# A change to a kernel

A Trainium2 kernel in Tile. Each change is traced through the code before it is run; then its result is given, and at the end why.

## The inputs

From the reference program:

~~~python
D_MODEL = 1024
BATCH = 1
SEQ = 256
DEPTH = 2
GRID_W = 64
CTX_LEN = 256
EPS = 1e-6
N_MOD = 6
SSD_HEADS = 16
SSD_HEAD_DIM = 64
SSD_INNER = SSD_HEADS * SSD_HEAD_DIM
SSD_GROUPS = 4
SSD_STATE = 128
SSD_CONV = 5
SSD_CHUNK = 128
SSD_BC = SSD_GROUPS * SSD_STATE
SSD_CONV_DIM = SSD_INNER + 2 * SSD_BC
SSD_STATE_COLS = SSD_CONV_DIM + 2 * SSD_HEADS
CF_CH = 1024
CF_KERNEL = 31
AB_IN = SSD_INNER + SSD_STATE_COLS + 2 * CF_CH
AB_OUT = SSD_INNER + CF_CH
HG_HEADS = 8
HG_DK = 128
HG_DV = D_MODEL // HG_HEADS
HG_KEY = HG_HEADS * HG_DK
HG_VAL = HG_HEADS * HG_DV
HG_CHUNK = 64
HG_IN = HG_KEY + 2 * HG_VAL + 2 * HG_KEY
N_EXPERTS = 16
N_EXPERT_GROUPS = 4
EXPERTS_PER_GROUP = N_EXPERTS // N_EXPERT_GROUPS
TOP_K = 2
D_EXPERT = 512
N_EVEN = (DEPTH + 1) // 2
N_ODD = DEPTH // 2
kernel_name = "hybrid_ssd_conformer_hgrn2_moe_dit"
~~~

The reference program's inputs, by name, type and shape:

~~~text
x: float32 [1, 256, 1024]
c: float32 [1, 1024]
ctx: float32 [1, 256, 1024]
c_ctx: float32 [1024]
mod_w: float32 [2, 1024, 6144]
mod_b: float32 [2, 6144]
norm_mix_g: float32 [2, 1024]
norm_ffn_g: float32 [2, 1024]
router_w: float32 [1024, 16]
router_b: float32 [16]
moe_w_gate: float32 [2, 16, 1024, 512]
moe_w_up: float32 [2, 16, 1024, 512]
moe_w_down: float32 [2, 16, 512, 1024]
ab_w_in: float32 [1, 1024, 5152]
ssd_conv_w: float32 [1, 5, 2048]
ssd_conv_b: float32 [1, 2048]
ssd_dt_bias: float32 [1, 2, 16]
ssd_a_log: float32 [1, 2, 16]
ssd_d: float32 [1, 16]
ssd_norm_g: float32 [1, 1024]
cf_dw_w: float32 [1, 31, 1024]
cf_dw_b: float32 [1, 1024]
cf_ln_g: float32 [1, 1024]
cf_ln_b: float32 [1, 1024]
ab_w_out: float32 [1, 2048, 1024]
hg_w_in: float32 [1, 1024, 5120]
hg_lb: float32 [2, 1024]
hg_norm_g: float32 [1, 128]
hg_w_out: float32 [1, 1024, 1024]
final_norm_g: float32 [1024]
~~~

## The kernel

This version passes the check below. Parts that the changes do not touch are left out, as marked.

~~~python
from contextlib import ExitStack
import concourse.bass as bass
# ... lines 3 to 8 stand in the diff
ALU = mybir.AluOpType
AX = mybir.AxisListType
PSUM = bass.MemoryType.PSUM
DRAM = bass.MemoryType.DRAM
D = 1024
# ... lines 14 to 17 left out
def bc(ap, shape):
    return ap.to_broadcast(shape)
class Stream:
# ... lines 21 to 24 left out
        self.tiles = {}
        self.loaded = 0
        self.rings = []
    def add(self, key, *src):
        self.index[key] = len(self.plan)
        self.plan.append((key, src))
    def ring(self, pool, depth, name, last=None):
        self.rings.append({"pool": pool, "depth": depth, "name": name, "used": 0,
                           "end": len(self.plan) if last is None else self.index[last] + 1})
        self.fill()
    def fill(self):
# ... lines 36 to 52 left out
    def done(self, key):
        self.tiles.pop(key)[1]["used"] -= 1
        self.fill()
def build(tc, I, out, dbg=None, stop=None, marks=None):
    nc = tc.nc
    ctx = ExitStack()
    def mark(label):
        if marks is not None:
            marks.append((label, int(nc.get_next_instruction_name()[2:])))
    PE, DV, SC, GP, SY = nc.tensor, nc.vector, nc.scalar, nc.gpsimd, nc.sync
    dbg = dbg or {}
    def dump(name, ap):
        if name in dbg:
            GP.dma_start(dbg[name], ap)
    def mm(o, l, r, start=True, stop=True):
        PE.matmul(o, l, r, start=start, stop=stop, skip_group_check=True)
    const = ctx.enter_context(tc.tile_pool(name="const", bufs=1))
    ringp = ctx.enter_context(tc.tile_pool(name="ringp", bufs=1))
    wp = ctx.enter_context(tc.tile_pool(name="wp", bufs=2))
    dram = ctx.enter_context(tc.tile_pool(name="dram", bufs=1, space=DRAM))
    ps = ctx.enter_context(tc.tile_pool(name="ps", bufs=1, space=PSUM))
    ctx.enter_context(tc.manual_schedule())
    NPS = [4, 2]
    def ps_acc():
# ... lines 77 to 84 stand in the diff
    w_in = I["ab_w_in"][0]
    w_out = I["ab_w_out"][0]
    hw_in = I["hg_w_in"][0]
    hw_out = I["hg_w_out"][0]
    def plan_mod(l, b):
        for kh in range(2):
            S.add(("mod", l, b, kh), rows(I["mod_w"][l], 512 * kh, 4, 512 * b, 512))
# ... lines 92 to 103 left out
    for b in (0, 2, 1, 3):
        plan_mod(0, b)
    CV_AT = {1: 0, 4: 1, 6: 2}
    def plan_cvg(i):
        S.add(("cvg", i), rows(w_in, 0, 8, CV0 + 128 * i, 128), rows(w_in, 0, 8, CG0 + 128 * i, 128))
    for i in range(8):
        S.add(("xbc", i), rows(w_in, 0, 8, XBC0 + 256 * ((i + 4) % 8), 256))
# ... lines 111 to 123 stand in the diff
        for hf in range(2):
# ... lines 125 to 132 stand in the diff
                for j in (2 * hb, 2 * hb + 1):
                    S.add(("hq", j), rows(hw_in, 0, 8, 256 * j, 256))
            else:
                for kh in range(2):
                    S.add(("hb", b, kh), rows(hw_in, 512 * kh, 4, 512 * b, 512))
    for b in (2, 3):
        for kh in range(2):
            S.add(("hb", b, kh), rows(hw_in, 512 * kh, 4, 512 * b, 512))
    for hf in range(2):
# ... lines 142 to 145 left out
    tmpc = stt.enter_context(tc.tile_pool(name="tmpc", bufs=1, side="right"))
# ... lines 147 to 149 left out
    xld = []
    for t in range(4):
        x = tmpc.tile([128, D], F32, name=f"xld{t}")
        SC.dma_start(x, (I["ctx"] if t < 2 else I["x"])[0, 128 * (t % 2):128 * (t % 2) + 128, :])
        xld.append(x)
# ... lines 155 to 173 left out
    GP.iota(jp, pattern=[[1, 128]], base=0, channel_multiplier=-1)
# ... lines 175 to 195 left out
    dskip = bcast_load("dskip", I["ssd_d"][0], 16)
# ... lines 197 to 202 left out
        DV.tensor_scalar(t, jp, 0.0, None, op0=op)
        return t
    ident = mask("ident", ALU.is_equal)
    mU = mask("mU", ALU.is_ge)
    mL = mask("mL", ALU.is_le)
    mSU = mask("mSU", ALU.is_gt)
    mSL = mask("mSL", ALU.is_lt)
# ... lines 210 to 228 left out
    def par(name, i=0, n=1):
        o = where[name] + i
        return pcolf[:, o:o + n]
    modc = [const.tile([128, 48, 2], F32, name=f"modc{l}") for l in range(2)]
    def mod_block(l, b):
        acc = ps_acc()
        for kh in range(2):
            w = S.get(("mod", l, b, kh))
            for k in range(4):
                mm(acc[32 * k:32 * k + 32], sT[:, 4 * kh + k, :], w[:, k, :], kh == 0, kh == 1)
            S.done(("mod", l, b, kh))
        sb = wp.tile([128, 512], F32, name="modsb", tag="tmp", bufs=2)
        SC.activation(sb, acc, AF.Copy)
        def fin():
            p = ps_tr()
            for c in range(4):
                mm(p[:, 2 * c:2 * c + 2], sb[:, 128 * c:128 * c + 128], qsel)
            DV.tensor_tensor(modc[l][:, 4 * b:4 * b + 4, :], p[:, 0:8].rearrange("p (c i) -> p c i", i=2),
                             bc(par("mod_b", 48 * l + 4 * b, 4)[:, :, None], [128, 4, 2]), op=ALU.add)
        return fin
    A1 = [const.tile([128, 8, 2], F32, name=f"A1{l}") for l in range(2)]
    A4 = [const.tile([128, 8, 2], F32, name=f"A4{l}") for l in range(2)]
    def mod_gain(dst, l, v, gname, k0=0, n=8):
# ... lines 252 to 254 left out
        for hf in range(2):
# ... lines 256 to 260 left out
    wsrc = [ctx.enter_context(tc.tile_pool(name="wbase", bufs=1))]
    npiece = [0]
    def prep(w, scale=None, eng=None):
# ... lines 264 to 266 left out
        hi = pool.tile([128, 1024], F32R, name="wh", tag="wh", bufs=2)
        lo = pool.tile([128, 1024], F32R, name="wl", tag="wl", bufs=2)
# ... lines 269 to 279 left out
    class Pieces:
# ... lines 281 to 286 left out
        def get(self, i):
# ... lines 288 to 292 left out
            return self.got.pop(i)
    def piece(key, i, last, **kw):
        def f():
            w = S.get(key)
            if w.shape[1] == 8:
                v = w[:, :, 128 * i:128 * i + 128]
            else:
                v = w[:, 2 * i:2 * i + 2, :]
            r = prep(v, **{k: (x() if k == "eng" else x) for k, x in kw.items()})
            if last:
                S.done(key)
            return r
        f.key = key
        return f
    mark("norm")
    stack_m = ExitStack()
    mid = stack_m.enter_context(tc.tile_pool(name="mid", bufs=1))
    stack_ea = ExitStack()
# ... lines 311 to 317 stand in the diff
        SC.activation(r, r, AF.Sqrt)
        DV.reciprocal(r, r)
# ... lines 320 to 326 stand in the diff
    xT0 = []
    def transposed(src, k):
        p = ps_tr()
        for t in range(4):
            PE.transpose(p[:, 128 * t:128 * t + 128], src[t](k), ident)
        return p
    for k in range(8):
        p = transposed([lambda k, x=x: x[:, 128 * k:128 * k + 128] for x in xld], k)
        x = cc(name="xT0")
        SC.activation(x, p, AF.Copy)
        xT0.append(x)
    def to_channels(p, k, gain, shift, hi, lo, perm=False):
        tmp = wp.tile([128, 512], F32, name="tmp", tag="tmp", bufs=2)
        SC.activation(tmp[:, 0:256], p[:, 0:256], AF.Identity, scale=gain[:, k, 1:2], bias=shift[:, k, 1:2])
        if perm:
            SC.activation(tmp[:, 256:512].rearrange("p (c r) -> p r c", r=4),
                          p[:, 256:512].rearrange("p (r c) -> p r c", r=4),
                          AF.Identity, scale=gain[:, k, 0:1], bias=shift[:, k, 0:1])
        else:
            SC.activation(tmp[:, 256:512], p[:, 256:512], AF.Identity, scale=gain[:, k, 0:1], bias=shift[:, k, 0:1])
        DV.tensor_copy(hi[:, k], tmp)
        DV.tensor_tensor(lo[:, k], tmp, hi[:, k].bitcast(F32), op=ALU.subtract)
    hpool = tc.tile_pool(name="ea", bufs=1, side="right")
# ... lines 350 to 357 left out
    eap = stack_ea.enter_context(hpool)
    hh = eap.tile([128, 8, 512], F32R, name="hh")
    hl = eap.tile([128, 8, 512], F32R, name="hl")
    for hf in range(2):
# ... lines 362 to 388 left out
    def merged(a, b):
        ta, tb = sum(x[0] for x in a), sum(x[0] for x in b)
        r, i, j, ca, cb = [], 0, 0, 0.0, 0.0
        while i < len(a) or j < len(b):
# ... lines 393 to 396 left out
            else:
                cb += b[j][0]
                r.append(b[j])
                j += 1
        return r
    def cm_gemm(acc, w, hh, hl, n=512, c0=0):
        h, l = w
        for k in range(8):
            mm(acc[:, 0:n], h[:, k], hh[:, k, c0:c0 + n], k == 0, False)
            mm(acc[:, 0:n], h[:, k], hl[:, k, c0:c0 + n], False, False)
        for k in range(8):
            mm(acc[:, 0:n], l[:, k], hh[:, k, c0:c0 + n], False, k == 7)
    UL = 602
    NU = 2
    co = [None] * 8
    def rows79(t, o):
        a = t[:, o:o + 64]
        return bass.AP(tensor=a.tensor, offset=a.offset, ap=[list(a.ap[0]), [79, 4], [1, 64]])
    def cf_evac(i, av, ag):
        while bgq and bgq[0][1] <= i - NU:
            run_bg()
        u = eap.tile([128, UL], F32, name="u", tag="u", bufs=NU)
        GP.memset(u, 0.0)
        sg = eap.tile([128, 512], F32, name="sg", tag="sg", bufs=2)
        SC.activation(sg, ag, AF.Sigmoid)
        DV.tensor_tensor(u[:, 15:271], av[:, 0:256], sg[:, 0:256], op=ALU.mult)
# ... lines 423 to 440 stand in the diff
    later = []
    def run_later():
        for f in later:
            f()
        later.clear()
    def cm_parts(P, n, hh, hl, done):
        def f():
            acc = ps_acc()
            cm_gemm(acc, P.get(n), hh, hl)
# ... lines 450 to 455 stand in the diff
            PA["v"] = acc
        def ga(acc):
            cf_evac(i, PA.pop("v"), acc)
        return cm_parts(P, n, hh, hl, va) + cm_parts(P, n + 1, hh, hl, ga)
    st1 = ExitStack()
    e1 = st1.enter_context(tc.tile_pool(name="e1", bufs=1))
# ... lines 462 to 468 stand in the diff
    def conv5(i, acc):
        x = xin[i % 2]
        SC.activation(x[:, 2:258], acc[:, 0:256], AF.Copy)
        SC.activation(x[:, 260:516], acc[:, 256:512], AF.Copy)
        a = e1.tile([128, 516], F32, name="xa", tag="xa", bufs=2)
        DV.tensor_scalar(a[:, 0:514], x[:, 0:514], par("sc_w", i), par("sc_b", i), op0=ALU.mult, op1=ALU.add)
        for k in range(1, 5):
            DV.scalar_tensor_tensor(a[:, 0:514], x[:, k:k + 514], par("sc_w", 16 * k + i), a[:, 0:514],
                                    op0=ALU.mult, op1=ALU.add)
        a2 = a.rearrange("p (s c) -> p s c", s=2)[:, :, 0:256]
        if i < 8:
# ... lines 480 to 486 stand in the diff
            for q in range(4):
                SC.activation(T[q][:, g, :], a2[:, q // 2, 128 * (q % 2):128 * (q % 2) + 128], AF.Silu)
            src = [BT[q][:, g, :] for q in range(4)]
            dst = [Bk[q][:, g, :] for q in range(4)]
        def fin():
            if i >= 12:
                return
            p = ps_tr()
            for q in range(4):
                PE.transpose(p[:, 128 * q:128 * q + 128], src[q], ident)
            for q in range(4):
                SC.activation(dst[q], p[:, 128 * q:128 * q + 128], AF.Copy)
        return fin
    wdz = e1.tile([128, 8, 128], F32, name="wdz")
    GP.memset(wdz, 0.0)
    GP.tensor_copy(wdz[:, :, 0:32], wdt)
    lst = [lambda: prep(wdz)]
    for i in range(8):
        lst += [piece(("xbc", i), 0, False), piece(("xbc", i), 1, True)]
        if i in CV_AT:
            lst += [piece(("cvg", CV_AT[i]), 0, False), piece(("cvg", CV_AT[i]), 1, True)]
    P = Pieces(lst)
    dtT = e1.tile([32, 512], F32, name="dtT")
    def dt_task():
        acc = ps_acc()
# ... lines 512 to 517 left out
    for i in range(8):
# ... lines 519 to 521 left out
        if i in CV_AT:
            tasks += cvg_tasks(CV_AT[i], P, n)
            n += 2
    run_tasks(tasks, 0.6)
    p = ps_tr()
    for t in range(4):
        PE.transpose(p[:, 32 * t:32 * t + 32], dtT[:, 128 * t:128 * t + 128], ident[0:32, 0:32])
# ... lines 529 to 533 left out
    run_later()
    DV.scalar_tensor_tensor(e, xdt, -1.0, xdt, op0=ALU.mult, op1=ALU.max)
    SC.activation(e, e, AF.Exp, scale=-1.0)
    DV.tensor_scalar(mx, xdt, 0.0, None, op0=ALU.max)
    DV.tensor_scalar(zz, e, 2.0, None, op0=ALU.add)
    DV.reciprocal(zz, zz)
    DV.tensor_tensor(zz, zz, e, op=ALU.mult)
    DV.tensor_tensor(z2, zz, zz, op=ALU.mult)
    DV.tensor_scalar(rr, z2, 1.0 / 17, None, op0=ALU.mult)
# ... lines 543 to 550 stand in the diff
    for d in range(2):
        p = ps_tr()
        r = la[:, d].rearrange("p t h -> p (t h)")
# ... lines 554 to 565 stand in the diff
    stack_s = ExitStack()
    sp = stack_s.enter_context(tc.tile_pool(name="sp", bufs=1))
    def stile(name, shape, bufs=1, dt=F32):
        return sp.tile(list(shape), dt, name=name, tag=name, bufs=bufs)
    def heads(x):
        return x.rearrange("p c (b q) -> p (c b) q", q=64)
    def hb(x, d, t, h0=0, n=16):
        return bc(x[:, d, t, h0:h0 + n][:, :, None], [128, n, 64])
    def state_tasks(d, t, Sin, Sout):
        r = []
        for hf in range(2):
            xe = {}
# ... lines 578 to 585 stand in the diff
                    G = 2 * hf + g
                    mm(acc[:, 256 * g:256 * g + 256], Bk[t][:, G, :], xe[g].rearrange("p h q -> p (h q)"))
                o = Sout()[:, 512 * hf:512 * hf + 512]
                if Sin is None:
                    SC.activation(o, acc, AF.Copy)
                else:
                    o3 = o.rearrange("p (h q) -> p h q", q=64)
                    GP.tensor_tensor(o3, Sin()[:, 512 * hf:512 * hf + 512].rearrange("p (h q) -> p h q", q=64),
                                     hb(dec, d, t, 8 * hf, 8), op=ALU.mult)
                    DV.tensor_tensor(o, o, acc, op=ALU.add)
            r += [(0.0, pre), (0.9, f)]
        return r
    SS = {}
    def Sx(name):
        def f():
            if name not in SS:
                SS[name] = stile("S", [128, D], 4)
            return SS[name]
        return f
    TY, CB = {}, {}
    def cb_task(t):
        def f():
            pcb = ps_acc()
            for g in range(4):
                mm(pcb[:, 128 * g:128 * g + 128], BT[t][:, g, :], CT[t][:, g, :])
            CB[t] = []
            for d in range(2):
                c = stile(f"cb{d}", [128, 4, 128])
                DV.tensor_tensor(c, pcb.rearrange("p (g l) -> p g l", g=4),
# ... lines 615 to 708 stand in the diff
            lst += [piece(("cvg", f[1]), 0, False), piece(("cvg", f[1]), 1, True)]
    P = Pieces(lst)
    fill = []
    n = 0
    for f in FILL:
        if f[0] == "cvg":
# ... lines 715 to 721 stand in the diff
    mark("z")
    sto_ = ExitStack()
    og = sto_.enter_context(tc.tile_pool(name="og", bufs=1))
    oh = [og.tile([128, 512], F32R, name=f"oh{c}") for c in range(8)]
    ol = [og.tile([128, 512], F32R, name=f"ol{c}") for c in range(8)]
    pss = ps_y()
    P = Pieces([piece(("z", i), 0, True) for i in range(8)])
    def z_task(i):
        def f():
            acc = ps_acc()
            cm_gemm(acc, P.get(i), hh, hl)
            run_later()
# ... lines 734 to 744 stand in the diff
                later2.append(lambda: [mm(pss[:, t:t + 1], yq[:, 128 * t:128 * t + 128], ones[:, 0:1],
                                          i == 0 and t == 0, i == 7) for t in range(4)])
            later.append(fin)
        return (5.5, f)
    later2 = []
    for i in range(8):
        us, f = z_task(i)
        f()
        while len(later2) > 1:
            later2.pop(0)()
        bg(us, 1.0)
    run_later()
    while later2:
        later2.pop(0)()
    rso = const.tile([128, 4], F32, name="rso")
    DV.tensor_scalar(rso, pss[:, 0:4], 1.0 / D, EPS, op0=ALU.mult, op1=ALU.add)
# ... lines 761 to 767 left out
    xp = ctx.enter_context(tc.tile_pool(name="xp", bufs=1, side="right"))
    X = xp.tile([128, 4, D], F32, name="X")
# ... lines 770 to 772 left out
    op_ = stack_o.enter_context(tc.tile_pool(name="op", bufs=1, side="right"))
    def ch_sum(src, sq=False):
# ... lines 775 to 796 left out
        SC.activation(mus, mu, AF.Copy, scale=1.0 / D)
# ... lines 798 to 829 left out
    for part in (0, 1):
        lst = []
        for hf in range(2):
# ... lines 833 to 836 left out
        P = Pieces(lst)
        o_h, o_l = ((oh, ol), (fh, fl_))[part]
        for hf in range(2):
            accs = tm_gemm(P, 4 * hf, lambda k, t: (o_h[k][:, 128 * t:128 * t + 128], o_l[k][:, 128 * t:128 * t + 128]), 4)
            for t in range(4):
                sl = slice(512 * hf, 512 * hf + 512)
                m = m2r[1 if t < 2 else 0]
                tmp = op_.tile([128, 512], F32, name="otmp", tag="otmp", bufs=2)
# ... lines 845 to 859 left out
    GP.iota(iot, pattern=[[1, 128]], base=0, channel_multiplier=0, allow_small_or_imprecise_dtypes=True)
    tokf = const.tile([128, 4], F32, name="tokf")
    GP.iota(tokf, pattern=[[128, 4]], base=0, channel_multiplier=1, allow_small_or_imprecise_dtypes=True)
# ... lines 863 to 865 left out
        DV.scalar_tensor_tensor(tmp, Xt, r, gain, op0=ALU.mult, op1=ALU.mult)
        DV.tensor_tensor(dst, tmp, shift, op=ALU.add)
    def moe(l, X, streams):
        nt = len(streams)
        T = 128 * nt
        CAP = 96 if nt == 4 else 64
# ... lines 872 to 877 left out
        def mt(name, shape, bufs=1, dt=F32):
            return mp.tile(list(shape), dt, name=name, tag=name, bufs=bufs)
        st2 = ExitStack()
        rp = st2.enter_context(tc.tile_pool(name=f"rp{l}", bufs=1))
# ... lines 882 to 888 left out
        for t in range(nt):
            sq = rp.tile([128, D], F32, name="sq", tag="sq", bufs=2)
            ss = rp.tile([128, 1], F32, name="ss", tag="ss", bufs=2)
# ... lines 892 to 910 left out
        wsrc.append(st3.enter_context(tc.tile_pool(name=f"mw{l}", bufs=1)))
# ... lines 912 to 932 left out
        og = first_max(gs, 4, "og")
# ... lines 934 to 938 left out
        DV.tensor_tensor(f4(ms), f4(sel), og4, op=ALU.mult)
        DV.tensor_tensor(ms, ms, ogb, op=ALU.add)
# ... lines 941 to 953 left out
        DV.tensor_tensor(oo, o1, o2, op=ALU.add)
# ... lines 955 to 1006 left out
        XT = {}
        def stage_b(e):
            hi, lo = mt("xh", [128, 8, CAP], 2, F32R), mt("xl", [128, 8, CAP], 2, F32R)
# ... lines 1010 to 1019 left out
        def gemm3(acc, lhs, P, i0, k0, nk, last):
            for j in range(nk // 2):
                wh, wl = P.get(i0 + j)
                for q in range(2):
                    k = k0 + 2 * j + q
                    a, b = lhs(k)
                    mm(acc[0:CAP], a, wh[:, q], k == 0, False)
                    mm(acc[0:CAP], a, wl[:, q], False, False)
                    mm(acc[0:CAP], b, wh[:, q], False, k == last)
        lst = []
        def pieces_of(*keys):
            for key in keys:
                for i in range(2):
                    lst.append(piece(key, i, i == 1, eng=lambda n=len(lst): GP if n % 4 == 3 else DV))
# ... lines 1034 to 1038 left out
        P = Pieces(lst)
        n = 0
        AG, HT = {}, {}
        def stage_d(e):
            ag, au = AG.pop(e)
            s = mt("sg", [CAP, 512], 2)
            SC.activation(s, ag[0:CAP], AF.Silu)
            DV.tensor_tensor(s, s, au[0:CAP], op=ALU.mult)
            return s
        def stage_t(e, s):
            p = ps_tr()
            for c in range(4):
                PE.transpose(p[:, CAP * c:CAP * c + CAP], s[:, 128 * c:128 * c + 128], ident[0:CAP, 0:CAP])
            hi, lo = mt("ah", [128, 4, CAP], 2, F32R), mt("al", [128, 4, CAP], 2, F32R)
            v = p[:, 0:4 * CAP].rearrange("p (c l) -> p c l", c=4)
            SC.activation(hi, v, AF.Copy)
# ... lines 1055 to 1067 stand in the diff
        stage_b(0)
        sprev = None
        for e in range(NEXP):
            hi, lo = XT.pop(e)
            ag, au = ps_acc(), ps_acc()
            gemm3(ag, lambda k: (hi[:, k], lo[:, k]), P, n, 0, 8, 7)
# ... lines 1074 to 1076 left out
            gemm3(au, lambda k: (hi[:, k], lo[:, k]), P, n, 0, 8, 7)
# ... lines 1078 to 1090 left out
        wsrc.pop()
        mark(f"comb{l}")
        sto = ExitStack()
        ov = sto.enter_context(tc.tile_pool(name=f"ov{l}", bufs=1))
        most = nc.values_load(cnti[0:1, 0:1], min_val=0, max_val=T)
        with tc.If(most > CAP):
            rvD = dram.tile([128, nt * 3, 16], F32, name=f"rvD{l}")
            SY.dma_start(rvD[:, :, :], rv.rearrange("p t i e -> p (t i) e"))
            with tc.For_i(0, NEXP, 1) as e:
# ... lines 1100 to 1106 left out
                for b in range(1, NB):
                    DV.tensor_scalar(col[:, :, 0], col[:, :, 0], -float(CAP), None, op0=ALU.add)
                    ir, ig = slots(lambda t, i: col[:, t, i:i + 1] if isinstance(i, int) else col[:, t, i])
                    gather(xg[0], ig)
                    xT = ov.tile([128, 8, CAP], F32, name="oxT")
                    for hf in range(2):
                        p = ps_tr()
                        for c in range(4):
                            k = 4 * hf + c
                            PE.transpose(p[:, CAP * c:CAP * c + CAP], xg[0][:, 128 * k:128 * k + 128], ident[0:CAP, 0:CAP])
                        SC.activation(xT[:, 4 * hf:4 * hf + 4], p[:, 0:4 * CAP].rearrange("p (c l) -> p c l", c=4), AF.Copy)
                    gu = []
                    for w in ("moe_w_gate", "moe_w_up"):
                        acc = ps_acc()
                        for kh in range(2):
                            wt_ = weights(w, 512 * kh, 4, 0, 512)
                            for k in range(4):
                                mm(acc[0:CAP], xT[:, 4 * kh + k], wt_[:, k], kh == 0 and k == 0, kh == 1 and k == 3)
                        gu.append(acc)
                    s_ = ov.tile([CAP, 512], F32, name="os")
                    SC.activation(s_, gu[0][0:CAP], AF.Silu)
                    DV.tensor_tensor(s_, s_, gu[1][0:CAP], op=ALU.mult)
                    p = ps_tr()
                    for c in range(4):
# ... lines 1131 to 1144 stand in the diff
        m5 = {}
        for i in sorted(set(streams)):
            m5[i] = fp.tile([128, D], F32, name=f"m5{i}")
            row_bcast(m5[i], lambda c, i=i: modc[l][:, 40 + c, i:i + 1])
        for t in range(nt):
            yt = fp.tile([128, 2, D], F32, name="yt", tag="yt", bufs=nt)
# ... lines 1151 to 1154 left out
            DV.tensor_tensor(X[:, t], X[:, t], yt[:, 0], op=ALU.add)
        st.close()
    iot_desc = const.tile([128, 16], F32, name="iot_desc")
    GP.iota(iot_desc, pattern=[[-1, 16]], base=32, channel_multiplier=0, allow_small_or_imprecise_dtypes=True)
    moe(0, X, [1, 1, 0, 0])
    dump("Xmoe0", X)
    if stop == "moe0":
# ... lines 1162 to 1174 stand in the diff
    lbc = const.tile([128, 5, 8], F32, name="lbc")
    h0, h1 = par("hg_lb", 0, 8), par("hg_lb", 8, 8)
    DV.tensor_tensor(lbc[:, 0], h0, h1, op=ALU.max)
    DV.tensor_tensor(lbc[:, 1], h0, lbc[:, 0], op=ALU.subtract)
    DV.tensor_tensor(lbc[:, 2], h1, lbc[:, 0], op=ALU.subtract)
    SC.activation(lbc[:, 1:3], lbc[:, 1:3], AF.Exp)
# ... lines 1181 to 1185 left out
    DV.tensor_tensor(lbc[:, 2], lbc[:, 3], lbc[:, 1], op=ALU.subtract)
# ... lines 1187 to 1189 left out
    def ht(name, shape, bufs=1, dt=F32):
        return hp.tile(list(shape), dt, name=name, tag=name, bufs=bufs)
# ... lines 1192 to 1197 left out
    for d in range(2):
        m = ht(f"mc{d}", [128, 128])
        DV.tensor_tensor(m, (mU, mL)[d], bd, op=ALU.mult)
        mC.append(m)
        m = ht(f"me{d}", [128, 128])
        DV.tensor_tensor(m, (mSL, mSU)[d], bd, op=ALU.mult)
        mE.append(m)
    mG = []
    for d in range(2):
        m = ht(f"mg{d}", [128, 132])
        for c in range(2):
            i = 64 * c + (31, 32)[d]
            DV.tensor_copy(m[:, 128 + c:129 + c], mC[d][:, i:i + 1])
            DV.tensor_scalar(m[:, 64 * c:64 * c + 64], mC[d][:, 64 * c:64 * c + 64], mC[d][:, i:i + 1], None,
                             op0=ALU.subtract)
            DV.tensor_copy(m[:, 130 + c:131 + c], bd[:, 64 * c:64 * c + 1])
        mG.append(m)
    hw = stg.enter_context(tc.tile_pool(name="hw", bufs=1))
    def hwt(name, shape, bufs=1, dt=F32):
        return hw.tile(list(shape), dt, name=name, tag=name, bufs=bufs)
    stx = ExitStack()
    hx = stx.enter_context(tc.tile_pool(name="hx", bufs=1))
    hh = hx.tile([128, 8, 512], F32R, name="hh")
    hl = hx.tile([128, 8, 512], F32R, name="hl")
# ... lines 1222 to 1228 stand in the diff
            DV.tensor_scalar(x[i].rearrange("p h d -> p (h d)"), X[:, t, 512 * i:512 * i + 512], r, None, op0=ALU.mult)
        xn.append(lambda k, x=x: x[k // 4][:, k % 4])
    for k in range(8):
        to_channels(transposed(xn, k), k, A1[1], modc[1][:, 0:8, :], hh, hl, perm=True)
# ... lines 1233 to 1235 left out
    def blk(b):
        return [piece(("hb", b, kh), i, i == 1) for kh in range(2) for i in range(2)]
    mark("hg")
    lst = []
    for hb in range(2):
        lst += blk(4 + hb)
        lst += [piece(("hq", j), i, i == 1) for j in (2 * hb, 2 * hb + 1) for i in range(2)]
        lst += blk(6 + hb) + blk(8 + hb)
    lst += blk(2) + blk(3)
    P = Pieces(lst)
    n = 0
    o_sb = [hwt(f"osb{a}", [128, 8, 128]) for a in range(2)]
    for hb in range(2):
        lbr, lb1 = hwt("lbr", [128, 512]), hwt("lb1", [128, 512])
        for dst, i in ((lbr, 2), (lb1, 4)):
            p = ps_tr()
            for c in range(4):
                PE.transpose(p[:, 128 * c:128 * c + 128], bc(lbc[:, i, 4 * hb + c:4 * hb + c + 1], [128, 128]), ident)
# ... lines 1254 to 1268 left out
        fl = lambda x: x.rearrange("p h d -> p (h d)")
        Sd, kend, qrel, att, em = [], {}, {}, {}, {}
        for d in range(2):
# ... lines 1272 to 1302 left out
            for a in range(2):
# ... lines 1304 to 1307 left out
                SC.activation(fl(x), p, AF.Exp)
                DV.tensor_tensor(x, x, kk[d, t], op=ALU.mult)
                kend[d, t] = x
                pk = ps_tr()
                for h in range(4):
                    PE.transpose(pk[:, 128 * h:128 * h + 128], kk[d, t][:, h], ident)
# ... lines 1314 to 1316 left out
                for hf in range(2):
                    pg = ps_acc()
                    pv = pg[:, 0:264].rearrange("p (h l) -> p h l", h=2)
                    for i in range(2):
                        mm(pv[:, i], lf[d, t][:, 2 * hf + i], mG[d])
                    hs = slice(2 * hf, 2 * hf + 2)
                    SC.activation(qr[:, hs], pv[:, :, 0:128], AF.Exp)
                    SC.activation(kr[:, hs], pv[:, :, 0:128], AF.Exp, scale=-1.0)
                    SC.activation(ee[:, hs], pv[:, :, 128:132], AF.Exp)
                DV.tensor_tensor(qr, qr, q[:, :, 128 * a:128 * a + 128], op=ALU.mult)
                DV.tensor_tensor(kr, kr, pk.rearrange("p (h l) -> p h l", h=4), op=ALU.mult)
                pa = ps_acc()
                for h in range(4):
                    mm(pa[:, 128 * h:128 * h + 128], kr[:, h], qr[:, h])
                x = hwt("w2", [128, 4, 128], 22)
# ... lines 1332 to 1343 stand in the diff
                a, cc_ = divmod(c, 2)
                r0 = 64 * cc_
                sm = hwt("sm", [128, 4, 128], 2)
# ... lines 1347 to 1353 stand in the diff
                        mm(p[:, 128 * h:128 * h + 128], kend[d, 2 + a][r0:r0 + 64, h], v[2 + a][r0:r0 + 64, h])
                    for h in range(4):
                        DV.scalar_tensor_tensor(Sd[d][:, h], Sd[d][:, h], em[d, a][:, h, 2 + cc_:3 + cc_],
# ... lines 1357 to 1367 stand in the diff
        n += 4
        for a in range(2):
            g = hwt("gs", [128, 4, 128], 2)
            SC.activation(g.rearrange("p h d -> p (h d)"), accs[a], AF.Silu)
            DV.tensor_tensor(g, g, bc(hgng[:, None, :], [128, 4, 128]), op=ALU.mult)
            ov = o_sb[a][:, 4 * hf:4 * hf + 4]
            DV.tensor_tensor(ov, ov, g, op=ALU.mult)
# ... lines 1375 to 1377 left out
    hwt = lambda name, shape, bufs=1, dt=F32: tw.tile(list(shape), dt, name=name, tag=name, bufs=bufs)
    mark("out1")
    oth, otl = hwt("oth", [128, 8, 256], dt=F32R), hwt("otl", [128, 8, 256], dt=F32R)
    for k in range(8):
        p = ps_tr()
        for a in range(2):
            PE.transpose(p[:, 128 * a:128 * a + 128], o_sb[a][:, k], ident)
# ... lines 1385 to 1387 left out
        SC.activation(hv, pv, AF.Copy)
        DV.tensor_tensor(lv, pv, hv.bitcast(F32), op=ALU.subtract)
    m2 = hwt("m2", [128, D])
    row_bcast(m2, lambda c: modc[1][:, 16 + c, 0:1])
    P = Pieces([piece(("ho", hf, kh), i, i == 1) for hf in range(2) for kh in range(2) for i in range(2)])
    for hf in range(2):
        accs = tm_gemm(P, 4 * hf, lambda k, t: (oth[:, k, 128 * t:128 * t + 128], otl[:, k, 128 * t:128 * t + 128]), 2)
        for a in range(2):
            sl = slice(512 * hf, 512 * hf + 512)
            tmp = hwt("gs", [128, 512], 2)
# ... lines 1398 to 1407 left out
    with tc.tile_pool(name="fin", bufs=1) as fp:
        fg = fp.tile([128, D], F32, name="fg")
        GP.dma_start(fg, bass.AP(tensor=I["final_norm_g"].tensor, offset=I["final_norm_g"].offset,
                                 ap=[[0, 128], [1, D]]))
        for a in range(2):
            sq = fp.tile([128, D], F32, name="sq", tag="sq", bufs=2)
            ss = const.tile([128, 1], F32, name="ss", tag="ss", bufs=4)
# ... lines 1415 to 1424 left out
_OUTS = [((1, 256, 1024), "float32")]
def kernel(**inputs):
# ... lines 1427 to 1437 left out
    shape, dtype = _OUTS[0]
# ... lines 1439 to 1443 left out
~~~

## The check

Each version is built for the chip and then run in the instruction-level simulator with its race detector on. The run must end, and the outputs must be finite and agree with the reference within bounds. A version can fail by a data race, a semaphore race, a deadlock, NaN or inf, wrong values, a read of memory that it has not written, or a refusal by the build. The simulator fills memory that was never written with NaN and refuses most reads of bytes that still belong to an earlier tile. Tile gives a tile its slot at its first write; tiles of one tag take their slots in the order in which the code first writes them, while other ready work may be reordered; a deadlock over slots is found when the kernel is built.

## Change 1, to the kernel above

~~~diff
--- before.py
+++ after.py
@@ -3,6 +3,7 @@
 import concourse.tile as tile
 from concourse import mybir
 F32 = mybir.dt.float32
+BF16 = mybir.dt.bfloat16
 F32R = mybir.dt.float32r
 I32 = mybir.dt.int32
 AF = mybir.ActivationFunctionType
@@ -77,8 +78,8 @@
         return ps.tile([128, 512], F32, name="acc", tag="acc", bufs=NPS[0])
     def ps_tr():
         return ps.tile([128, 512], F32, name="tr", tag="tr", bufs=NPS[1])
-    def ps_y():
-        return ps.tile([128, 1024], F32, name="y", tag="y", bufs=1)
+    def ps_y(shape=(128, 512)):
+        return ps.tile(list(shape), F32, name="y", tag="y", bufs=2)
     S = Stream(nc)
     def rows(ap, r0, n, c0, w):
         return ap[r0:r0 + 128 * n, c0:c0 + w].rearrange("(k p) c -> p k c", p=128)
@@ -111,13 +112,15 @@
         if i in CV_AT:
             plan_cvg(CV_AT[i])
     FILL = []
+    MODS = [("mod", 0, b) for b in range(4, 12)] + [("mod", 1, b) for b in range(12)]
     for i in range(3, 8):
-        FILL += [("cvg", i), ("mod", 2 * i - 2), ("mod", 2 * i - 1)] if i < 7 else [("cvg", i)]
+        FILL.append(("cvg", i))
+        FILL += MODS[5 * (i - 3):5 * (i - 3) + 5] if i < 7 else []
     for f in FILL:
         if f[0] == "cvg":
             plan_cvg(f[1])
         else:
-            plan_mod(0, f[1])
+            plan_mod(f[1], f[2])
     for i in range(8):
         S.add(("z", i), rows(w_in, 0, 8, Z0 + 128 * i, 128))
     for part in (0, 1):
@@ -125,8 +128,6 @@
             for kh in range(2):
                 S.add(("o", part, hf, kh), rows(w_out, 1024 * part + 512 * kh, 4, 512 * hf, 512))
     plan_moe(0)
-    for b in range(12):
-        plan_mod(1, b)
     for hb in range(2):
         for b in (4 + hb, None, 6 + hb, 8 + hb):
             if b is None:
@@ -311,7 +312,7 @@
     def cc(shape=(128, 512), dt=F32, name="cc"):
         return mid.tile(list(shape), dt, name=name, tag="cc", bufs=20)
     def tt(dt=F32, name="tt"):
-        return mid.tile([128, 8, 128], dt, name=name, tag="tt", bufs=4)
+        return mid.tile([128, 4, 128], dt, name=name, tag="tt", bufs=8)
     def rstd_of(ss, n, name):
         r = wp.tile([128, ss.shape[1]], F32, name=name, tag=name, bufs=4)
         DV.tensor_scalar(r, ss, 1.0 / n, EPS, op0=ALU.mult, op1=ALU.add)
@@ -320,7 +321,7 @@
         return r
     for t in range(4):
         ss = const.tile([128, 1], F32, name="ss", tag="ss", bufs=4)
-        SC.activation(ps_y(), xld[t], AF.Square, accum_out=ss)
+        SC.activation(wp.tile([128, D], BF16, name="sqd", tag="tmp", bufs=2), xld[t], AF.Square, accum_out=ss)
         r = rstd_of(ss, D, "rst")
         DV.tensor_scalar(xld[t], xld[t], r, None, op0=ALU.mult)
     pcols([0, 1])
@@ -423,18 +424,20 @@
         DV.tensor_tensor(rows79(u, 286), av[:, 256:512].rearrange("p (r c) -> p r c", c=64),
                          sg[:, 256:512].rearrange("p (r c) -> p r c", c=64), op=ALU.mult)
         co[i] = cc(name="co")
-        ca = eap.tile([128, 572], F32, name="ca", tag="ca", bufs=1)
+        ca = [eap.tile([128, 572], F32, name="ca", tag="ca", bufs=2) for _ in range(2)]
         def tap(k):
             def f():
                 w = par("cf_w", 8 * k + i)
                 if k == 0:
-                    DV.tensor_scalar(ca, u[:, 0:572], w, par("cf_b", i), op0=ALU.mult, op1=ALU.add)
-                elif k < 30:
-                    DV.scalar_tensor_tensor(ca, u[:, k:k + 572], w, ca, op0=ALU.mult, op1=ALU.add)
+                    DV.tensor_scalar(ca[0], u[:, 0:572], w, par("cf_b", i), op0=ALU.mult, op1=ALU.add)
+                elif k == 1:
+                    DV.tensor_scalar(ca[1], u[:, 1:573], w, None, op0=ALU.mult)
                 else:
-                    DV.scalar_tensor_tensor(co[i][:, 0:256], u[:, 30:286], w, ca[:, 0:256], op0=ALU.mult, op1=ALU.add)
-                    DV.scalar_tensor_tensor(co[i][:, 256:512].rearrange("p (r c) -> p r c", c=64),
-                                            rows79(u, 301), w, rows79(ca, 271), op0=ALU.mult, op1=ALU.add)
+                    DV.scalar_tensor_tensor(ca[k % 2], u[:, k:k + 572], w, ca[k % 2], op0=ALU.mult, op1=ALU.add)
+                if k == 30:
+                    DV.tensor_tensor(co[i][:, 0:256], ca[0][:, 0:256], ca[1][:, 0:256], op=ALU.add)
+                    DV.tensor_tensor(co[i][:, 256:512].rearrange("p (r c) -> p r c", c=64),
+                                     rows79(ca[0], 271), rows79(ca[1], 271), op=ALU.add)
             return f
         for k in range(31):
             bgq.append((len(bgq), i, tap(k)))
@@ -450,6 +453,10 @@
             run_later()
             done(acc)
         return [(5.1, f)]
+    def mod_task(l, b):
+        f = mod_block(l, b)
+        run_later()
+        later.append(f)
     PA = {}
     def cvg_tasks(i, P, n):
         def va(acc):
@@ -462,7 +469,7 @@
     xin = [e1.tile([128, 518], F32, name=f"xin{i}") for i in range(2)]
     for x in xin:
         GP.memset(x, 0.0)
-    xs = [tt(name="xs") for _ in range(4)]
+    xs = [[tt(name="xs") for _ in range(2)] for _ in range(4)]
     BT = [cc([128, 4, 128], name="BT") for _ in range(4)]
     CT = [cc([128, 4, 128], name="CT") for _ in range(4)]
     Bk = [cc([128, 4, 128], name="Bk") for _ in range(4)]
@@ -480,7 +487,7 @@
             t = eap.tile([128, 512], F32, name="xsT", tag="sg", bufs=2)
             SC.activation(t.rearrange("p (s c) -> p s c", s=2), a2, AF.Silu)
             src = [t[:, 128 * q:128 * q + 128] for q in range(4)]
-            dst = [xs[q][:, i, :] for q in range(4)]
+            dst = [xs[q][i // 4][:, i % 4, :] for q in range(4)]
         else:
             g = (i - 8) % 4
             T = BT if i < 12 else CT
@@ -543,8 +550,8 @@
     for c in (15, 13, 11, 9, 7, 5, 3):
         DV.scalar_tensor_tensor(rr, rr, 1.0 / c, z2, op0=ALU.add, op1=ALU.mult)
     DV.scalar_tensor_tensor(rr, rr, 1.0, zz, op0=ALU.add, op1=ALU.mult)
-    sm7 = mid.tile([128, 7, 2, 4, 16], F32, name="sm7")
-    dt, la, ac, nac, eac, dte_, dec = (sm7[:, i] for i in range(7))
+    sm5 = mid.tile([128, 5, 2, 4, 16], F32, name="sm5")
+    dt, la, eac, dte_, dec = (sm5[:, i] for i in range(5))
     DV.scalar_tensor_tensor(dt.rearrange("p d t h -> p (d t h)"), rr, 2.0, mx, op0=ALU.mult, op1=ALU.add)
     for d in range(2):
         DV.tensor_tensor(la[:, d], dt[:, d], bc(anegb[:, None, 16 * d:16 * d + 16], [128, 4, 16]), op=ALU.mult)
@@ -554,12 +561,8 @@
         mm(p[:, 0:64], (mU, mL)[d], r)
         mm(p[:, 64:128], (mSL, mSU)[d], r)
         mm(p[:, 128:192], ones, r)
-        fl = lambda x: x[:, d].rearrange("p t h -> p (t h)")
-        DV.tensor_copy(fl(ac), p[:, 0:64])
-        DV.tensor_scalar(fl(nac), p[:, 0:64], -1.0, None, op0=ALU.mult)
-        SC.activation(fl(eac), p[:, 0:64], AF.Exp)
-        SC.activation(fl(dte_), p[:, 64:128], AF.Exp)
-        SC.activation(fl(dec), p[:, 128:192], AF.Exp)
+        SC.activation(sm5[:, 2:5, d].rearrange("p i t h -> p i (t h)"),
+                      p[:, 0:192].rearrange("p (i x) -> p i x", i=3), AF.Exp)
         DV.tensor_tensor(dte_[:, d], dte_[:, d], dt[:, d], op=ALU.mult)
     st1.close()
     mark("ssd")
@@ -578,8 +581,8 @@
             def pre(hf=hf, xe=xe):
                 for g in range(2):
                     G = 2 * hf + g
-                    xe[g] = stile("xd", [128, 4, 64], 6)
-                    GP.tensor_tensor(xe[g], heads(xs[t])[:, 4 * G:4 * G + 4], hb(dte_, d, t, 4 * G, 4), op=ALU.mult)
+                    xe[g] = stile("xd", [128, 4, 64], 8)
+                    GP.tensor_tensor(xe[g], heads(xs[t][hf])[:, 4 * g:4 * g + 4], hb(dte_, d, t, 4 * G, 4), op=ALU.mult)
             def f(hf=hf, xe=xe):
                 acc = ps_acc()
                 for g in range(2):
@@ -615,94 +618,111 @@
                                  bc((mU, mL)[d][:, None, :], [128, 4, 128]), op=ALU.mult)
                 CB[t].append(c)
         return (0.9, f)
-    G0, G1, G2 = {}, {}, {}
+    G0, G1, G2, G3, YB = {}, {}, {}, {}, {}
+    def st_B(t, g):
+        b = []
+        for d in range(2):
+            x = stile(f"sb{d}", [128, 4, 128])
+            m = (mU, mL)[d]
+            if d:
+                GP.tensor_tensor(x, bc(m[:, None, :], [128, 4, 128]),
+                                 bc(la[:, d, t, 4 * g:4 * g + 4][:, :, None], [128, 4, 128]), op=ALU.mult)
+            else:
+                for r in range(4):
+                    SC.activation(x[:, r], m, AF.Copy, scale=la[:, d, t, 4 * g + r:4 * g + r + 1])
+            b.append(x)
+        G0[t, g] = b
     def st_T(t, g):
-        pF, pB = ps_tr(), ps_tr()
-        for r in range(4):
-            PE.transpose(pB[:, 128 * r:128 * r + 128], bc(ac[:, 1, t, 4 * g + r:4 * g + r + 1], [128, 128]), ident)
-        for r in range(4):
-            PE.transpose(pF[:, 128 * r:128 * r + 128], bc(ac[:, 0, t, 4 * g + r:4 * g + r + 1], [128, 128]), ident)
+        b = G0.pop((t, g))
+        p = ps_tr()
+        for d in range(2):
+            mm(p, (mSL, mSU)[d], b[d].rearrange("p h l -> p (h l)"), d == 0, d == 1)
+        G1[t, g] = p
+    def st_E(t, g):
+        p = G1.pop((t, g))
         sg = stile("seg", [128, 4, 128], 2)
-        for r in range(4):
-            SC.activation(sg[:, r], pB[:, 128 * r:128 * r + 128], AF.Identity, bias=nac[:, 1, t, 4 * g + r:4 * g + r + 1])
-        G0[t, g] = (pF, sg)
-    def st_E(t, g):
-        pF, sg = G0.pop((t, g))
-        for r in range(4):
-            h = 4 * g + r
-            DV.scalar_tensor_tensor(sg[:, r], pF[:, 128 * r:128 * r + 128], ac[:, 0, t, h:h + 1], sg[:, r],
-                                    op0=ALU.subtract, op1=ALU.min)
-        SC.activation(sg, sg, AF.Exp)
+        SC.activation(sg.rearrange("p h l -> p (h l)"), p, AF.Exp)
         xd = []
         for d in range(2):
-            x = stile("xd", [128, 4, 64], 6)
-            GP.tensor_tensor(x, heads(xs[t])[:, 4 * g:4 * g + 4], hb(dt, d, t, 4 * g, 4), op=ALU.mult)
+            x = stile("xd", [128, 4, 64], 8)
+            GP.tensor_tensor(x, heads(xs[t][g // 2])[:, 4 * (g % 2):4 * (g % 2) + 4], hb(dt, d, t, 4 * g, 4), op=ALU.mult)
             xd.append(x)
-        G1[t, g] = (sg, xd)
+        G2[t, g] = (sg, xd)
     def st_M(t, g):
-        sg, xd = G1.pop((t, g))
+        sg, xd = G2.pop((t, g))
         sc = []
         for d in range(2):
             s = stile("sc", [128, 4, 128], 4)
             (GP if d else DV).tensor_tensor(s, sg, bc(CB[t][d][:, g:g + 1, :], [128, 4, 128]), op=ALU.mult)
             sc.append(s)
-        G2[t, g] = (sc, xd)
+        G3[t, g] = (sc, xd)
     def st_Y(t, g):
-        sc, xd = G2.pop((t, g))
-        if g == 0:
-            TY[t] = ps_y()
-        y = TY[t]
-        for r in range(4):
-            h = 4 * g + r
-            for d in range(2):
-                mm(y[:, 64 * h:64 * h + 64], sc[d][:, r, :], xd[d][:, r, :], d == 0, d == 1)
-    def fin_tasks(t, Sf, Sb):
-        xv = heads(xs[t])
+        sc, xd = G3.pop((t, g))
+        if g % 2 == 0:
+            YB[t, g // 2] = ps_y()
+        y = YB[t, g // 2]
+        for d in range(2):
+            for r in range(4):
+                c = 2 * (g % 2) + r // 2
+                mm(y[64 * (r % 2):64 * (r % 2) + 64, 128 * c:128 * c + 128], xd[d][:, r, :], sc[d][:, r, :],
+                   d == 0 and g % 2 == 0 and r < 2, False)
+    YT = {}
+    def off_tasks(t, hf, Sf, Sb):
+        xv = heads(xs[t][hf])
         def f0():
-            GP.tensor_tensor(xv, xv, bc(dskip[:, :, None], [128, 16, 64]), op=ALU.mult)
-            xf = xs[t].rearrange("p c q -> p (c q)")
-            DV.tensor_tensor(xf, TY.pop(t), xf, op=ALU.add)
+            GP.tensor_tensor(xv, xv, bc(dskip[:, 8 * hf:8 * hf + 8, None], [128, 8, 64]), op=ALU.mult)
         r = [(0.0, f0)]
         for d, S_ in ((0, Sf), (1, Sb)):
             if S_ is None:
                 continue
-            for hf in range(2):
-                def f(d=d, S_=S_, hf=hf):
-                    acc = ps_acc()
-                    for g in range(2):
-                        G = 2 * hf + g
-                        mm(acc[:, 256 * g:256 * g + 256], CT[t][:, G, :], S_()[:, 256 * G:256 * G + 256])
-                    off = stile("t2", [128, 8, 64], 2)
-                    DV.tensor_tensor(off, acc.rearrange("p (h q) -> p h q", q=64), hb(eac, d, t, 8 * hf, 8), op=ALU.mult)
-                    yv = xv[:, 8 * hf:8 * hf + 8, :]
-                    GP.tensor_tensor(yv, yv, off, op=ALU.add)
-                r.append((0.9, f))
+            def f(d=d, S_=S_):
+                acc = ps_acc()
+                for g in range(2):
+                    G = 2 * hf + g
+                    mm(acc[:, 256 * g:256 * g + 256], CT[t][:, G, :], S_()[:, 256 * G:256 * G + 256])
+                off = stile("t2", [128, 8, 64], 2)
+                DV.tensor_tensor(off, acc.rearrange("p (h q) -> p h q", q=64), hb(eac, d, t, 8 * hf, 8), op=ALU.mult)
+                GP.tensor_tensor(xv, xv, off, op=ALU.add)
+            r.append((0.9, f))
         return r
-    side = state_tasks(0, 0, None, Sx("f0")) + state_tasks(1, 1, None, Sx("b1"))
+    def id_task(t, hf):
+        def f():
+            y = YB.pop((t, hf))
+            for c in range(4):
+                mm(y[:, 128 * c:128 * c + 128], xs[t][hf][:, c, :], ident, False, c == 3)
+            YT[t, hf] = tt(name="yT")
+            SC.activation(YT[t, hf].rearrange("p c l -> p (c l)"), y, AF.Copy)
+        return (1.0, f)
+    side = state_tasks(1, 1, None, Sx("b1")) + state_tasks(0, 0, None, Sx("f0"))
     side += state_tasks(0, 1, Sx("f0"), Sx("f1")) + state_tasks(1, 0, Sx("b1"), Sx("b0"))
     order = [(t, g) for t in range(4) for g in range(4)]
     carry = {0: (None, Sx("b1")), 1: (Sx("f0"), None), 2: (Sx("f1"), Sx("b3")), 3: (Sx("f2"), Sx("b0"))}
-    for i in range(len(order) + 2):
+    side.insert(0, (0.0, lambda: st_B(0, 0)))
+    for i in range(len(order) + 3):
         def tick(i=i):
             if 0 <= i - 2 < len(order):
                 st_Y(*order[i - 2])
             if i < len(order):
                 st_T(*order[i])
-        def tock(i=i):
             if 0 <= i - 1 < len(order):
                 st_M(*order[i - 1])
             if i < len(order):
                 st_E(*order[i])
-        side.append((1.8, tick))
-        if 0 <= i - 1 < len(order) and order[i - 1][1] == 0:
-            side.append(cb_task(order[i - 1][0]))
-        side.append((0.0, tock))
-        if 0 <= i - 2 < len(order) and order[i - 2][1] == 3:
-            t = order[i - 2][0]
-            side += fin_tasks(t, *carry[t])
-            if t == 1:
-                side += state_tasks(1, 3, Sx("b0"), Sx("b3"))
-                side += state_tasks(0, 2, Sx("f1"), Sx("f2"))
+            if i + 1 < len(order):
+                st_B(*order[i + 1])
+        side.append((3.0, tick))
+        if i < len(order) and order[i][1] == 0:
+            side.append(cb_task(order[i][0]))
+        for hf in range(2):
+            t, k = divmod(i - 2 * hf, 4)
+            if k == 2 and 0 <= t < 4:
+                side += off_tasks(t, hf, *carry[t])
+            if k == 3 and 0 <= t < 4:
+                side.append(id_task(t, hf))
+        if i == 6:
+            side += state_tasks(1, 3, Sx("b0"), Sx("b3"))
+        if i == 8:
+            side += state_tasks(0, 2, Sx("f1"), Sx("f2"))
     lst = []
     for f in FILL:
         if f[0] == "cvg":
@@ -715,7 +735,7 @@
             fill += cvg_tasks(f[1], P, n)
             n += 2
         else:
-            fill.append((2.0, lambda b=f[1]: later.append(mod_block(0, b))))
+            fill.append((3.3, lambda f=f: mod_task(f[1], f[2])))
     run_tasks(merged(fill, side), 0.8)
     run_later()
     stack_s.close()
@@ -734,11 +754,10 @@
             sz = og.tile([128, 512], F32, name="sz", tag="sz", bufs=2)
             SC.activation(sz, acc, AF.Silu)
             def fin():
-                p = ps_tr()
+                yq = og.tile([128, 512], F32, name="yq", tag="yq", bufs=2)
                 for t in range(4):
-                    PE.transpose(p[:, 128 * t:128 * t + 128], xs[t][:, i, :], ident)
-                yq = og.tile([128, 512], F32, name="yq", tag="yq", bufs=2)
-                DV.tensor_tensor(sz, p, sz, op=ALU.mult)
+                    sl = slice(128 * t, 128 * t + 128)
+                    DV.tensor_tensor(sz[:, sl], sz[:, sl], YT[t, i // 4][:, i % 4, :], op=ALU.mult)
                 SC.activation(yq, sz, AF.Square)
                 SC.activation(oh[i], sz, AF.Copy)
                 DV.tensor_tensor(ol[i], sz, oh[i].bitcast(F32), op=ALU.subtract)
@@ -1055,13 +1074,12 @@
             DV.tensor_tensor(lo, v, hi.bitcast(F32), op=ALU.subtract)
             HT[e] = (hi, lo)
         def stage_e(e, n):
-            y = ps_y()
             hi, lo = HT.pop(e)
-            for hf in range(2):
-                gemm3(y[:, 512 * hf:512 * hf + 512], lambda k: (hi[:, k], lo[:, k]), P, n + 2 * hf, 0, 4, 3)
             o = mt("yo", [CAP, D], 2)
             for hf in range(2):
-                SC.activation(o[:, 512 * hf:512 * hf + 512], y[0:CAP, 512 * hf:512 * hf + 512], AF.Copy)
+                y = ps_y()
+                gemm3(y, lambda k: (hi[:, k], lo[:, k]), P, n + 2 * hf, 0, 4, 3)
+                SC.activation(o[:, 512 * hf:512 * hf + 512], y[0:CAP], AF.Copy)
             scatter(o, IR.pop(e))
         stage_a(0)
         stage_a(1)
@@ -1131,14 +1149,13 @@
                         PE.transpose(p[:, CAP * c:CAP * c + CAP], s_[:, 128 * c:128 * c + 128], ident[0:CAP, 0:CAP])
                     aT = ov.tile([128, 4, CAP], F32, name="oaT")
                     SC.activation(aT, p[:, 0:4 * CAP].rearrange("p (c l) -> p c l", c=4), AF.Copy)
-                    y = ps_y()
+                    o = ov.tile([CAP, D], F32, name="oy")
                     for hf in range(2):
                         wt_ = weights("moe_w_down", 0, 4, 512 * hf, 512)
+                        y = ps_y()
                         for k in range(4):
-                            mm(y[0:CAP, 512 * hf:512 * hf + 512], aT[:, k], wt_[:, k], k == 0, k == 3)
-                    o = ov.tile([CAP, D], F32, name="oy")
-                    for hf in range(2):
-                        SC.activation(o[:, 512 * hf:512 * hf + 512], y[0:CAP, 512 * hf:512 * hf + 512], AF.Copy)
+                            mm(y[0:CAP], aT[:, k], wt_[:, k], k == 0, k == 3)
+                        SC.activation(o[:, 512 * hf:512 * hf + 512], y[0:CAP], AF.Copy)
                     scatter(o, ir)
         sto.close()
         fp = st.enter_context(tc.tile_pool(name=f"fp{l}", bufs=1))
@@ -1162,13 +1179,6 @@
         ctx.close()
         return
     mark("mod1")
-    pf = None
-    for b in range(12):
-        f = mod_block(1, b)
-        if pf:
-            pf()
-        pf = f
-    pf()
     mod_gain(A1, 1, 1, "mix_g")
     mod_gain(A4, 1, 4, "ffn_g")
     mark("norm1")
@@ -1222,7 +1232,7 @@
     xn = []
     for t in range(4):
         ss = const.tile([128, 1], F32, name="ss", tag="ss", bufs=4)
-        SC.activation(ps_y(), X[:, t], AF.Square, accum_out=ss)
+        SC.activation(wp.tile([128, D], BF16, name="sqd", tag="tmp", bufs=2), X[:, t], AF.Square, accum_out=ss)
         r = rstd_of(ss, D, "rst")
         x = [hwt("w2", [128, 4, 128], 22) for _ in range(2)]
         for i in range(2):
@@ -1332,12 +1342,11 @@
                 DV.tensor_tensor(x, pa.rearrange("p (h l) -> p h l", h=4), bc(mC[d][:, None, :], [128, 4, 128]),
                                  op=ALU.mult)
                 qrel[d, a], att[d, a], em[d, a] = qr, x, ee
-        y = ps_y()
-        yv = y.rearrange("p (a h d) -> p a h d", a=2, h=4)
+        yv = [ps_y([128, 4, 128]) for _ in range(2)]
         for a in range(2):
             for d in range(2):
                 for h in range(4):
-                    mm(yv[:, a, h], att[d, a][:, h], v[2 + a][:, h], d == 0 and h == 0, False)
+                    mm(yv[a][:, h], att[d, a][:, h], v[2 + a][:, h], d == 0 and h == 0, False)
         for step in range(4):
             for d in range(2):
                 c = step if d == 0 else 3 - step
@@ -1347,7 +1356,7 @@
                 for h in range(4):
                     SC.activation(sm[:, h], Sd[d][:, h], AF.Copy, scale=em[d, a][:, h, cc_:cc_ + 1])
                 for h in range(4):
-                    mm(yv[r0:r0 + 64, a, h], qrel[d, a][:, h, r0:r0 + 64], sm[:, h], False, False)
+                    mm(yv[a][r0:r0 + 64, h], qrel[d, a][:, h, r0:r0 + 64], sm[:, h], False, False)
                 if step < 3:
                     p = ps_acc()
                     for h in range(4):
@@ -1357,11 +1366,11 @@
                                                 p[:, 128 * h:128 * h + 128], op0=ALU.mult, op1=ALU.add)
         for a in range(2):
             sq = hwt("sm", [128, 4, 128], 2)
-            SC.activation(sq, yv[:, a], AF.Square)
+            SC.activation(sq, yv[a], AF.Square)
             ss = hwt("ss4", [128, 4], 2)
             DV.tensor_reduce(ss, sq, axis=AX.X, op=ALU.add)
             r = rstd_of(ss, 128, "rst4")
-            DV.tensor_tensor(o_sb[a][:, 4 * hb:4 * hb + 4], yv[:, a], bc(r[:, :, None], [128, 4, 128]), op=ALU.mult)
+            DV.tensor_tensor(o_sb[a][:, 4 * hb:4 * hb + 4], yv[a], bc(r[:, :, None], [128, 4, 128]), op=ALU.mult)
     mark("gate1")
     for hf in range(2):
         accs = tm_gemm(P, n, lhs_in(2), 2)
~~~

### Trace

**Step 1. The diff, hunk by hunk.**
- `BF16` is added.
- `ps_y` becomes two [128,512] slots under tag `y`, in place of one [128,1024].
- `MODS` and `FILL` carry all remaining mod blocks of both layers; the layer-1 plan and the later `mod_block(1, b)` loop go.
- `tt` is [128,4,128] with 8 slots; `xs` becomes `xs[q][half]`.
- The square scratch `sqd` is bf16 under `tmp` (two places).
- The 31-tap convolution uses two `ca` accumulators, joined at k=30.
- `mod_task` is new.
- `sm7` becomes `sm5`, and three Exp activations become one.
- `xd` has 8 slots.
- The SSD core adds `st_B`, `sb0`, `sb1`, a matmul in `st_T`, transposed `y`, `off_tasks`, `id_task`, `YT` and new scheduling.
- The z stage reads `YT`.
- `stage_e`, the overflow branch and the hg stage use one `y` tile per bank.

**Step 2. PSUM space.** `acc` takes 4 banks, `tr` 2, and `y` 2 × 2048 B = 2. That is 8 of 8, as before.

**Step 3. Plan against use.** `MODS` has 8 + 12 = 20 entries. i=3 takes 0:5, i=6 takes 15:20, and i=7 takes none. Planning and `fill` both walk `FILL`, so `S.get` keeps plan order. Ten mod keys now lie between two `cvg` keys instead of four. Does `Pieces` reach across them? Its `get` body is left out. `f.key = key` gives it a key to test, but the gate is not visible.

**Step 4. `mod_task` and `tmp`.** Block n writes `sb` in slot 0. Block n+1 writes slot 1, then `run_later()` runs fin n, which frees slot 0. Block n+2 takes slot 0. Two slots suffice for five in a row. After the last one `cvg` 7 calls `run_later`, and another call follows `run_tasks`. `modc[1]` is complete well before `mod_gain(A1, 1, ...)`. Whether the `mod_b` columns of layer 1 are loaded by then depends on left-out lines.

**Step 5. `sqd`.** 1024 × 2 B = 2048 B, equal to the tag's size. `accum_out=ss` is F32, and the Trainium skill (ScalarE activation tables) says that the accumulator adds the fp32 results, so the bf16 output does not coarsen the sum.

**Step 6. Convolution.** k=0 writes `ca[0]` and k=1 writes `ca[1]` from `u[:, 1:573]`. k=2 adds to `ca[0]`, and k=30 reads `u[:, 30:602]` with `UL = 602`, inside the tile. The join follows in the same call. `rows79(ca, 271)` ends at 271+237+64 = 572, exactly the width. Odd taps have finished by k=29. The next channel's `ca` pair is first written after the last tap of this one, as `bgq` is ordered. No element lacks a writer.

**Step 7. `sm5`.** Indices 2, 3, 4 are `eac`, `dte_`, `dec`. They receive columns 0:64, 64:128 and 128:192, the three products in the same order. The printed users of `ac` and `nac` are gone.

**Step 8. The decay matrix.** `jp` is column minus partition. For d=0, `mSL[k,s]` holds where s<k, and b holds `mU[k,l]·la[k]`, k≤l. The product is the sum over s<k≤l, zero if l≤s. For d=1 it is the sum over l≤k<s, zero if s≤l. Their total is the forward exponent on one side and the backward on the other, zero on the diagonal. The old `min` chose the same values. `la` is written before `st1.close()`. The matmul is 512 columns, one bank, start at d=0 only. `st_B` on GpSimd touches SBUF only.

**Step 9. The pipeline, by hand.**
- `st_B(0,0)` runs first. Tick 0 runs T(0), E(0), B(1), then `cb_task(0)`.
- Tick 1 runs T(1), M(0), E(1), B(2). Tick 2 runs Y(0) first.
- At tick 4, M(3) reads `CB[0]`, and `cb_task(1)` follows the tick, so the single `cb0` and `cb1` slots are safe.
- Tick 17 runs Y(15). Tick 18 is empty.
- `xd` holds at most 4 from E plus 2 from a state task, under 8. `seg` and `sc` stay within 2 and 4. Each `tr` tile is produced and read in one tick.

**Step 10. Accumulation bits in `y`.** For g even, d=0: r=0 starts on partitions 0–63, r=1 starts on 64–127. r=2 and r=3 use columns 128:256 with start False. The skill's PSUM page says that `first_mm` clears the whole bank over the written quadrants, so those bits are clear and the write overwrites. Could r=1's start clear r=0's bits? It covers quadrants 2 and 3 only. d=1 adds. g odd uses columns 256:512, still clear, with no start. `id_task` then adds `xs` transposed through `ident` to all four column blocks, with every bit set. Head 4(g%2)+r lands at block 2(g%2)+r//2, partition 64(r%2), matching the channel order that `xs[:, c, :]` gives.

**Step 11. When `xs` is altered.** `f0` scales by `dskip` in place. For half 0 it comes after tick 4t+2, while E reads that half at 4t and 4t+1. For half 1 it comes after 4t+4, with reads at 4t+2 and 4t+3. States of t=0 and t=1 precede all ticks. State (1,3) stands at i=6 against `f0` at 14, and state (0,2) at i=8 against 10. `id_task` for half 0 follows Y at 4t+3, and for half 1 at 4t+5. The last, (3,1), is at i=17. None sees scaled data too early.

**Step 12. Slots of S and `tt`.** S writes b1, f0, f1, b0. b3 comes at i=6, when b1's last reader was at i=4. f2 comes at i=8, after `off_tasks(1, 1)`, which is appended earlier in the same trip and is f0's last reader. For `tt`, eight `xs` fill eight slots. `YT[0,0]` is written after the identity matmuls, the last readers of `xs[0][0]`. `YT[0,1]` at i=5 needs `xs[0][1]`, not the second-oldest tile `xs[1][0]`, which lives to i=7. Strict rotation would lock here, but the allocator takes from a free pool, and `xs[0][1]` has been released. Tags such as `w2` with mixed lifetimes fit that. The cycle does not form.

**Step 13. z stage.** `YT[t, i//4][:, i%4, :]` is [channel, token], matching `sz[:, 128t:128t+128]`. All eight `YT` are written before z, and `mid` is still open.

**Step 14. Remaining `y` users.** `pss` holds one slot. `stage_e` starts at k=0 in each tile. hg starts each `yv[a]` at d=0, h=0, its own bank, and `yv[a][r0:r0+64, h]` keeps the old partitions. The overflow branch is alike.

**Step 15. SBUF.** `sb0` and `sb1` add 4096 B, `xd` 2048 B, `ca` 2304 B (2288 B padded to a multiple of 32), and `sm5` gives back 1024 B, so the SSD peak grows 7424 B. Constants and ring depths are left out, so no total can be formed.

**Step 16. Weighing.** No printed line yields a fault. The riskiest new access is `YT` reusing `xs` slots after the in-place scaling, closed by `id_task` standing at k==3, after `off_tasks` and the last Y. Left open are the 7 KiB of growth, the prefetch gate and the layer-1 columns. The forecast is that it passes, with a refusal for space as the next likeliest.

Verdict before the run: it passes the check (chance of passing: 77 in 100).

### Result

The version passed the check.

## Why change 1 passed

A near version deadlocked:

~~~text
DeadlockException: Deadlock detected!
Tile wring_2103 (needed by I-2104, InstDMACopy from kernel.py::47) is waiting for a slot of tag 'wring' (without tag= or offset=, a tile's tag is its name) of pool 'ringp' (bufs=3); all of that tag's slots are held by wring_1908, wring_1914, wring_1938.
Tile cb0_1986 (needed by I-1987, InstTensorTensor from kernel.py::617) is waiting for a slot of tag 'cb0' (without tag= or offset=, a tile's tag is its name) of pool 'sp' (bufs=1); all of that tag's slots are held by cb0_1698.
If the tiles on a line above must be live at the same time, raise bufs= for their tag or give some of them another tag.
  line 1449, in kernel: with _tile.TileContext(nc) as tc:
~~~

From that version to this one:

~~~diff
--- before.py
+++ after.py
@@ -79,6 +79,6 @@
     def ps_tr():
         return ps.tile([128, 512], F32, name="tr", tag="tr", bufs=NPS[1])
-    def ps_y(shape=(128, 512), dt=F32):
-        return ps.tile(list(shape), dt, name="y", tag="y", bufs=2)
+    def ps_y(shape=(128, 512)):
+        return ps.tile(list(shape), F32, name="y", tag="y", bufs=2)
     S = Stream(nc)
     def rows(ap, r0, n, c0, w):
@@ -322,5 +322,5 @@
     for t in range(4):
         ss = const.tile([128, 1], F32, name="ss", tag="ss", bufs=4)
-        SC.activation(ps_y([128, D], BF16), xld[t], AF.Square, accum_out=ss)
+        SC.activation(wp.tile([128, D], BF16, name="sqd", tag="tmp", bufs=2), xld[t], AF.Square, accum_out=ss)
         r = rstd_of(ss, D, "rst")
         DV.tensor_scalar(xld[t], xld[t], r, None, op0=ALU.mult)
@@ -700,6 +700,4 @@
     side.insert(0, (0.0, lambda: st_B(0, 0)))
     for i in range(len(order) + 3):
-        if i < len(order) and order[i][1] == 0:
-            side.append(cb_task(order[i][0]))
         def tick(i=i):
             if 0 <= i - 2 < len(order):
@@ -714,4 +712,6 @@
                 st_B(*order[i + 1])
         side.append((3.0, tick))
+        if i < len(order) and order[i][1] == 0:
+            side.append(cb_task(order[i][0]))
         for hf in range(2):
             t, k = divmod(i - 2 * hf, 4)
@@ -1233,5 +1233,5 @@
     for t in range(4):
         ss = const.tile([128, 1], F32, name="ss", tag="ss", bufs=4)
-        SC.activation(ps_y([128, D], BF16), X[:, t], AF.Square, accum_out=ss)
+        SC.activation(wp.tile([128, D], BF16, name="sqd", tag="tmp", bufs=2), X[:, t], AF.Square, accum_out=ss)
         r = rstd_of(ss, D, "rst")
         x = [hwt("w2", [128, 4, 128], 22) for _ in range(2)]
~~~

The tightest place is the one slot each of `cb0` and `cb1`, written by `stile(f"cb{d}", [128, 4, 128])` with the default `bufs=1`. Tick i runs `st_M(*order[i - 1])`, one group behind `st_T`. At i=4, tick 4 therefore still reads `CB[0]` for group (0, 3). This version appends `side.append(cb_task(order[i][0]))` after `side.append((3.0, tick))`, so that read is issued before the t=1 tile is first written. The same holds at i=8 and i=12, and `cb_task(0)` still precedes M(0) in tick 1.

The near version appended `cb_task` before the tick. The second `cb0` tile then needed the slot while the old tile's last reader stood later in the code. For d=0 both the new write and that `st_M` multiply are on `DV`. The message says so: `cb0_1986` waits and `cb0_1698` holds the only slot. That these are the tiles of t=1 and t=0 is likely; the message gives no t. The `wring` wait is likely a knock-on, since stuck work cannot release weight tiles. That a slot is taken at first write comes from the statement of the check; that it is freed only after the tile's last accessor comes from Tile's release, which depends on all accessors of the tile. The slot count and order come from the code.

The near version also wrote the square scratch as bf16 into PSUM. Its message does not mention this.

On a chip. No chip run of this version is shown, and a pass in the simulator leaves that open.

The trace in hindsight. The forecast was right. Step 9 decided it: "At tick 4, M(3) reads `CB[0]`, and `cb_task(1)` follows the tick" is exactly the order that the near version lacked. Recounted: 7424 bytes of growth, 572 as the end of `rows79(ca[0], 271)`, ten mod keys against four, and the slot lives of S, `xd` and `yT` all agree with the code.

Steps 3, 4 and 15 left doubts on left-out lines: the prefetch gate of `Pieces`, the loading of the layer-1 `mod_b` columns, and the SBUF total. The pass settles all three for this build and simulator run. Step 12 rested partly on inference about the allocator, though the language's free pool supports it, and the pass agrees.

To carry over. When a software pipeline is restaged over a tag with `bufs=1`, find the trip where the producer starts the next tile and check that the lagging stage's last read of the old tile is issued before that first write.
